# A change to a kernel

A Trainium2 kernel in raw Bass. Each change is traced through the code before it is run; then its result is given, and at the end why.

## The inputs

From the reference program:

~~~python
D_MODEL = 1024
BATCH = 1
SEQ = 1024
DEPTH = 1
DEC_BATCH = 8
DEC_SEQ = 8
PAST_LEN = 2048
PAGE_SIZE = 128
H_ATT = 8
DH_ATT = 64
H_IDX = 8
D_IDX = 64
TOPK_MAX = 256
Q_BLOCK = 128
LRU_W = 512
LRU_BLOCKS = 8
LRU_BS = LRU_W // LRU_BLOCKS
CONV_W = 4
LRU_C = 8.0
H_MEM = 4
DH_MEM = 128
N_MEM = 256
D_FF = 2816
N_BRANCH = 3
EPS = 1e-6
IN_SIZES = (H_ATT * DH_ATT, H_ATT * DH_ATT, H_ATT * DH_ATT, H_IDX * D_IDX, D_IDX, H_IDX,
            LRU_W, LRU_W, H_MEM * DH_MEM, N_BRANCH * D_MODEL)
D_IN = sum(IN_SIZES)
kernel_name = "hybrid_dsa_rglru_memxattn_macaron_step"
~~~

The reference program's inputs, by name, type and shape:

~~~text
x_prompt: float32 [1, 1024, 1024]
x_sample: float32 [8, 8, 1024]
cache_k: float32 [1, 160, 128, 8, 64]
cache_v: float32 [1, 160, 128, 8, 64]
cache_kidx: float32 [1, 160, 128, 64]
page_table: int32 [8, 16]
cache_mem_k: float32 [1, 8, 256, 4, 128]
cache_mem_v: float32 [1, 8, 256, 4, 128]
state_conv: float32 [1, 8, 3, 512]
state_h: float32 [1, 8, 512]
mem_prompt: float32 [1, 256, 1024]
norm_ffn1_g: float32 [1, 1024]
w_ffn1_in: float32 [1, 1024, 5632]
w_ffn1_out: float32 [1, 2816, 1024]
norm_mix_g: float32 [1, 1024]
w_in: float32 [1, 1024, 6728]
q_norm_g: float32 [1, 64]
k_norm_g: float32 [1, 64]
w_attn_o: float32 [1, 512, 1024]
conv_w: float32 [1, 4, 512]
conv_b: float32 [1, 512]
lru_wa: float32 [1, 8, 64, 64]
lru_ba: float32 [1, 512]
lru_wi: float32 [1, 8, 64, 64]
lru_bi: float32 [1, 512]
lru_lambda: float32 [1, 512]
w_lru_o: float32 [1, 512, 1024]
norm_mem_g: float32 [1, 1024]
w_mem_kv: float32 [1, 1024, 1024]
mem_q_norm_g: float32 [1, 128]
mem_k_norm_g: float32 [1, 128]
w_mem_o: float32 [1, 512, 1024]
w_out: float32 [1, 1024, 1024]
norm_ffn2_g: float32 [1, 1024]
w_ffn2_in: float32 [1, 1024, 5632]
w_ffn2_out: float32 [1, 2816, 1024]
~~~

## The kernel

This version passes the check below. Parts that the changes do not touch are left out, as marked.

~~~python
from contextlib import ExitStack, contextmanager
import numpy as np
import concourse.bass as bass
from concourse import mybir
F32 = mybir.dt.float32
F32R = mybir.dt.float32r
BF16 = mybir.dt.bfloat16
I32 = mybir.dt.int32
ALU = mybir.AluOpType
ACT = mybir.ActivationFunctionType
AX = mybir.AxisListType
P = 128
SEQ = 1024
DEC_B = 8
DEC_T = 8
NS = DEC_B * DEC_T
NT = SEQ + NS
D = 1024
KT = D // P
D_FF = 2816
H = 8
DH = 64
HD = H * DH
# ... lines 24 to 29 left out
N_MEM = 256
# ... lines 31 to 34 left out
TAKEN = -3e38
# ... lines 36 to 51 left out
    def at(self, name, shape, dt, offset):
        self.n += 1
        return self.nc.alloc_sbuf_tensor_at(f"{name}_{self.n}", shape, dt, offset=offset)
# ... lines 55 to 57 left out
    def sem(name):
        given.append(nc.alloc_semaphore(name=name))
        return given[-1]
# ... lines 61 to 64 left out
AT_W = AT_H + 2 * KT * NT * 4
AT_C = AT_W + 9 * 4096
AT_X = AT_C + 4096
AT_A = AT_X + KT * NT * 4
AT_END = 229344
AT_B = AT_END - 14592
def transposes_pe(pe, nc, jobs, ident, bank, ready, evicted, done):
    for n, job in enumerate(jobs):
        for sem, value in job["needs"]:
# ... lines 74 to 76 left out
        at = 0
# ... lines 78 to 82 left out
def transposes_evict(eng, copy, jobs, which, bank, done, evicted):
    for n, job in enumerate(jobs):
        if n % 2 != which:
            continue
# ... lines 87 to 97 left out
class Operands:
# ... lines 99 to 104 left out
    def __init__(self, sem, mem, bank, bank_t, x, gain, ones, ident, tag, first_bank, small, hi_order=HI_ORDER, lo_order=LO_ORDER):
        self.bank, self.bank_t, self.x, self.gain, self.ones, self.ident = bank, bank_t, x, gain, ones, ident
# ... lines 107 to 114 left out
        self.root = mem.at(f"op_root{tag}", [P, 9], F32, small)
# ... lines 116 to 122 left out
    def act_table(self, act):
        act.wait_ge(self.eps_set, 1)
        act.activation(self.root[:, 8:9], self.eps[:, 0:1], ACT.Sqrt)
    def act_root(self, act, s, squares):
# ... lines 127 to 129 left out
        out = act.activation(self.root[:, first:full], squares[:, first:full], ACT.Sqrt, bias=self.eps[:, 0:1],
                             scale=1.0 / D)
        if last > full:
            out = act.activation(self.root[0:NS, full:last], squares[0:NS, full:last], ACT.Sqrt,
                                 bias=self.eps[0:NS, 0:1], scale=1.0 / D)
        out.then_inc(self.rooted, 1)
    def dve_invert(self, dve, s):
# ... lines 137 to 139 left out
        out = dve.reciprocal(self.root[:, first:full], self.root[:, first:full])
        if last > full:
            out = dve.reciprocal(self.root[0:NS, full:last], self.root[0:NS, full:last])
        out.then_inc(self.inverted, 1)
    def dve_diag(self, dve, s, tiles=None):
# ... lines 145 to 148 left out
        for t in tiles or range(first, last):
            w = TT[t][1]
            dve.tensor_scalar(self.diag[0:w, t - first, 0:w], self.ident[0:w, 0:w], self.root[0:w, t:t + 1], None,
# ... lines 152 to 235 left out
class Feed:
# ... lines 237 to 239 left out
    def __init__(self, sem, mem, bank, bank_t, ops, x, raw, w_hi, w_lo, w_in, w_out, tag, start=FIRST, turned=0):
        self.bank, self.bank_t, self.ops, self.x = bank, bank_t, ops, x
        self.start, self.turned = start, turned
# ... lines 243 to 313 left out
    def high_part(self, act, p):
# ... lines 315 to 330 left out
        act.copy(self.ring_hi[(p + self.turned) % self.RING], self.source(p)).then_inc(self.high, 1)
    def low_part(self, pool, p):
        pool.wait_ge(self.high, p + 1)
        pool.tensor_tensor(self.ring_lo[(p + self.turned) % self.RING], self.source(p), self.ring_hi[(p + self.turned) % self.RING].bitcast(F32),
                           ALU.subtract).then_inc(self.low, 1)
    def out_low_part(self, dve, i, n):
        p = PIECES * i + 2 * OPS + n
        dve.wait_ge(self.high, p + 1)
        dve.tensor_tensor(self.ring_lo[(p + self.turned) % self.RING], self.source(p), self.ring_hi[(p + self.turned) % self.RING].bitcast(F32),
                          ALU.subtract).then_inc(self.low_out, 1)
    def last_low_part(self, dve, i, t):
        p = PIECES * i + OPS * t + A22
        if i < self.ROUNDS:
            dve.wait_ge(self.high, p + 1)
            dve.tensor_tensor(self.ring_lo[(p + self.turned) % self.RING], self.source(p),
                              self.ring_hi[(p + self.turned) % self.RING].bitcast(F32),
# ... lines 347 to 376 left out
    def product(self, pe, g, n):
# ... lines 378 to 396 left out
        hi, lo = self.ring_hi[(p + self.turned) % self.RING], self.ring_lo[(p + self.turned) % self.RING]
# ... lines 398 to 400 left out
    def down(self, pe, i, hooks, after=None):
# ... lines 402 to 405 left out
        def part(j, c, r, start, stop):
            p = PIECES * i + 14 + 2 * (j // 4) + r
            hi, lo = self.ring_hi[(p + self.turned) % self.RING], self.ring_lo[(p + self.turned) % self.RING]
# ... lines 409 to 468 left out
    def on_act(self, act, hooks, first_highs):
        for i in range(self.ROUNDS):
# ... lines 471 to 500 left out
            if turn:
# ... lines 502 to 507 left out
                continue
# ... lines 509 to 522 left out
        to, other = ((u2, s1), (self.gate(g, 0), s1), (u3, u2), (u2, u2), (self.up[:, w:2 * w], u3),
                     (self.up[:, 0:w], u3), (self.gate(g, 1), u2))[n]
# ... lines 525 to 533 left out
        at = slice(c * w, (c + 1) * w)
# ... lines 535 to 537 left out
    def add(self, dve, i, j):
# ... lines 539 to 542 left out
        to = self.x[:, j, t0:t0 + 2 * w].rearrange("p (c n) -> p c n", c=2)
# ... lines 544 to 546 left out
        dve.scalar_tensor_tensor(to, self.bank_t[:, b:b + 2, 0:w], 0.5, to, ALU.mult, ALU.add).then_inc(self.x_added, 1)
# ... lines 548 to 666 left out
def decoder_step(nc, I, O):
    ctx = ExitStack()
    with ctx:
        mem = Memory(nc)
        bank_t = ctx.enter_context(nc.psum_tensor("bank", [P, 8, 512], F32))
        bank = [bank_t[:, b, :] for b in range(8)]
# ... lines 673 to 678 left out
        ident = mem.at("ident", [P, P], F32, AT_C)
        ones = mem.at("ones", [P, P], F32, AT_C + 512)
        ones_half = mem.at("ones_half", [P, P], F32, AT_C + 1024)
        ident16 = mem.at("ident16", [P, P], BF16, AT_C + 1536)
        par = mem.at("par", [P, N_ROWS], F32, AT_C + 1792)
        def column(name, k=0, n=1):
            return par[:, ROWS[name] + k:ROWS[name] + k + n]
        misc = dict(cb=mem.at("cb", [P, P], F32, AT_C + 2208), cb16=mem.at("cb16", [P, P], BF16, AT_C + 2720),
                    t8=mem.at("t8", [P, DEC_T], F32, AT_C + 2976), cb8=mem.at("cb8", [NS, DEC_T], F32, AT_C + 3008),
                    b8=mem.at("b8", [NS, NS], F32, AT_C + 3040),
                    spread=mem.at("spread", [P, 2 * NS], F32, AT_C + 3296))
        bias = mem.at("bias", [P, 36 * P], BF16, AT_B)
# ... lines 691 to 697 left out
        with phase(nc) as sem:
            ops1 = Operands(sem, mem, bank, bank_t, x, column("g_ffn1", 0, KT), ones, ident, "_ffn1", 7, AT_C + 3808)
            feed1 = Feed(sem, mem, bank, bank_t, ops1, x, raw, w_hi, w_lo, I["w_ffn1_in"][0], I["w_ffn1_out"][0],
                         "_ffn1")
            (set_sp, set_between, set_pool, set_boxes, set_pe_hooks, set_act, set_act_hooks, set_dve,
             set_dve_hooks, set_first_highs) = setup_and_feed(nc, sem, mem, bank, feed1, x, ident, ones, ones_half, ident16, par, misc, I)
# ... lines 704 to 707 left out
            mix_sp, mix_pool, mix_pe, mix_act, mix_dve, mix_next, last_values = mixing_inputs(
                nc, sem, mem, bank, feed1, norm_mix, x, x_kept, h_hi, h_lo, raw, w_hi, w_lo, ident, I, O, scratch,
                bias, bias_s, rep, misc, column, m_hi, m_lo)
# ... lines 711 to 752 left out
        rq = mem.at("rq", [P, 8, 12], F32, AT_B - 512)
        with phase(nc) as sem:
            kh_sp, kh_pool, kh_pe, kh_act, kh_dve, kh_after = keys_and_heads(
                nc, sem, mem, bank, ident, ones, column, raw, w_hi, w_lo, qT, kT, qmT, mkT, mv, rq, I, O, scratch,
                mix_next, m_hi, m_lo, last_values)
            ops2 = Operands(sem, mem, bank, bank_t, x, column("g_ffn2", 0, KT), ones, ident, "_ffn2", 6, AT_C + 3904,
                            PLAIN_ORDER, PLAIN_ORDER)
            feed2 = Feed(sem, mem, bank, bank_t, ops2, x, raw, w_hi, w_lo, I["w_ffn2_in"][0], I["w_ffn2_out"][0],
# ... lines 761 to 763 left out
            att_sp, att_pool, att_pe, att_act, att_dve, att_prefetch, att_stack = attention(
                nc, sem, mem, bank, bank_t, ident, ident16, qT, kT, qmT, mkT, mv, rq, bias, bias_s, rep, I, O, mg_tail,
# ... lines 766 to 813 left out
def setup_and_feed(nc, sem, mem, bank, feed, x, ident, ones, ones_half, ident16, par, misc, I):
# ... lines 815 to 820 left out
    ssq = mem.at("set_ssq", [P, 9], F32, AT_C + 4032)
# ... lines 822 to 831 left out
    turned = sem("turned")
# ... lines 833 to 842 left out
    jobs = []
    for t, (t0, w) in enumerate(TT):
        for half in range(2):
            jobs.append(dict(
# ... lines 847 to 850 left out
    jobs[0]["needs"].append((made, 3))
    jobs.insert(8, dict(src=[prow[:, :]], dst=par[:, :], psum=lambda b: b[:, 0:N_ROWS],
# ... lines 853 to 856 left out
    def turn(pe, n):
        job = jobs[n]
# ... lines 859 to 862 left out
        at = 0
# ... lines 864 to 867 left out
        mm.then_inc(turned, 1)
    def evict(eng, copy, n):
        job = jobs[n]
        eng.wait_ge(turned, n + 1)
        copy(job["dst"], job["psum"](slot(n))).then_inc(evicted if n < 9 else late_evicted, 1)
    def square(act, t):
# ... lines 874 to 878 left out
        act.activation(junk, xin[t][0:w, :].rearrange("p (k n) -> p k n", k=KT), ACT.Square,
                       accum_out=ssq[0:w, t:t + 1]).then_inc(squared, 1)
# ... lines 881 to 893 left out
    def on_pool(pool):
        pool.memset(ident[:, :], 0.0).then_inc(cleared, 1)
        pool.memset(ident16[:, :], 0.0).then_inc(cleared, 1)
        pool.memset(ones[:, :], 1.0).then_inc(made, 1)
        pool.wait_ge(cleared, 2)
        for m in (ident, ident16):
# ... lines 900 to 983 left out
    def constants(dve):
# ... lines 985 to 990 left out
        for e in range(2):
            dve.tensor_copy(misc["spread"][DH:DH + H, e * NS:(e + 1) * NS].rearrange("p (h t) -> p h t", h=H),
                            ident[DH:DH + H, DH:DH + H].unsqueeze(2).to_broadcast([H, H, DEC_T]))
# ... lines 994 to 1001 left out
def results(nc, sem, mem, bank, feed, x, ident, O):
    early = mem.at("rows_early", [P, D], F32, AT_A + 13312)
    rows = mem.at("rows", [P, 5, D], F32, AT_H)
    turned, evicted = sem("y_turned"), [sem("y_evicted_act"), sem("y_evicted_dve")]
# ... lines 1006 to 1014 left out
    def turn(pe, b, t, half):
# ... lines 1016 to 1018 left out
        mm.then_inc(turned, 1)
# ... lines 1020 to 1026 left out
    def late_evicted(eng, m):
        if by[m]:
            eng.wait_ge(evicted[1], sum(by[:m + 1]))
        else:
            eng.wait_ge(evicted[0], N0 + m + 1 - sum(by[:m + 1]))
    def late_turn(pe, m):
        for before in range(m - 1, -1, -1):
# ... lines 1034 to 1047 left out
    def act_hooks(act, i, t, n):
        if t == 0 and n == 2 and FROM <= i < FROM + N0:
# ... lines 1050 to 1052 left out
            act.wait_ge(turned, i - FROM + 1)
            act.copy(early[:, half * 512:(half + 1) * 512], bank[2][:, :]).then_inc(evicted[0], 1)
    def late_evict(eng, copy, m, me):
        t, half = LATE[m]
        w = TT[t][1]
        if by[m] == me:
            eng.wait_ge(turned, N0 + m + 1)
# ... lines 1060 to 1081 left out
class NormBehind:
    EARLY_AT = 12
    SUM_AT = 19
    def __init__(self, sem, mem, bank, feed, x, gain, ones, hi, lo, tag):
# ... lines 1086 to 1090 left out
        self.eps = mem.at(f"neps{tag}", [P, 1], F32, AT_C + 4000)
# ... lines 1092 to 1146 left out
    def act_root(self, act, c):
# ... lines 1148 to 1150 left out
        act.activation(self.rs[:, t0:t0 + w], self.bank[c][:, 0:w], ACT.Sqrt, bias=self.eps[:, 0:1],
                       scale=1.0 / D).then_inc(self.rooted, 1)
# ... lines 1153 to 1203 left out
class Indexer:
    def __init__(self):
        self.order = [2, 3, 4, 5, 6, 7, "S"]
        window = {2: (15, 19), 3: (20, 27), 4: (29, 38), 5: (41, 53), 6: (55, 69), 7: (71, 87)}
        self.jobs = []
        self.slots = {}
        self.of_block = {}
        for i in self.order[:-1]:
            keys = (i + 1) * P
            mine = [(i, h, k0, min(512, keys - k0)) for h in range(H) for k0 in range(0, keys, 512)]
            a, b = window[i]
            self.of_block[i] = range(len(self.jobs), len(self.jobs) + len(mine))
            for n, job in enumerate(mine):
                self.slots.setdefault(a + n * (b - a) // len(mine), []).append(len(self.jobs))
                self.jobs.append(job)
# ... lines 1219 to 1224 left out
def bias_at(i):
    return i * (i + 1) // 2 * P
def mixing_inputs(nc, sem, mem, bank, feed, norm, x, x_kept, h_hi, h_lo, raw, w_hi, w_lo, ident, I, O, scratch, bias, bias_s, rep, misc, column, m_hi, m_lo):
# ... lines 1228 to 1240 left out
    at = AT_X
# ... lines 1242 to 1255 left out
    qi_s = place("qi_s", [P, DEC_B, 2, H, DEC_T], F32, 2 * DEC_B * NS * 4)
# ... lines 1257 to 1261 left out
    kk_lo = place("kk_lo", [P, SEQ], F32R, SEQ * 4)
    qq = place("qq", [P, H, P], F32R, H * P * 4)
    kw_rows = place("kw_rows", [P, 9, DH + H], F32, 9 * (DH + H) * 4)
# ... lines 1265 to 1315 left out
    qq_by = qq[:, :, :].rearrange("p (j e) c -> p e j c", e=2)
# ... lines 1317 to 1499 left out
    def on_pe(pe):
# ... lines 1501 to 1510 left out
        def sample_dots(job):
            b = job % DEC_B
            pe.wait_ge(kx_copied, job + 1)
            if job == 0:
                pe.wait_ge(qi_placed, 2 * H)
# ... lines 1516 to 1541 left out
        def prompt_dots(m):
            i, h, k0, w = ix.jobs[m]
# ... lines 1544 to 1550 left out
            pe.matmul(out, qq[:, h, :], kk_hi[:, k0:k0 + w], start=True, stop=False)
            pe.matmul(out, qq[:, h, :], kk_lo[:, k0:k0 + w], start=False, stop=True).then_inc(dots, 1)
        def turn_v(n):
            j = units[n][1]
            pe.wait_ge(evicted, 3 * (n + 1))
            if j == 0:
                pe.wait_ge(relued, len(ix.jobs))
# ... lines 1558 to 1601 left out
        for q, (n, c) in enumerate(order):
# ... lines 1603 to 1620 left out
            if n == EARLY and c == 0:
# ... lines 1622 to 1627 left out
                pe.matmul(bank[7][:, 0:NS], misc["spread"][DH:DH + H, :],
                          kw[DH:DH + H, SEQ:NT], start=True, stop=True).then_inc(kw_turned, 1)
# ... lines 1630 to 1657 left out
    def on_act(act):
# ... lines 1659 to 1678 left out
        def evict(q):
# ... lines 1680 to 1703 left out
            elif kind == "v":
                if j == 0 and c == 0:
                    act.wait_ge(summed, len(ix.jobs))
# ... lines 1707 to 1716 left out
        def lru_sigmoids(j):
# ... lines 1718 to 1720 left out
            for m in range(6):
# ... lines 1722 to 1724 left out
                act.activation((gr, ig)[g][:, t0:t0 + w], bank[6 + m % 2][:, 0:w], ACT.Sigmoid,
                               bias=column(("ba", "bi")[g], j)).then_inc(gated, 1)
            act.wait_ge(lam, 2)
            act.wait_ge(gated, 6 * j + 6)
            act.activation(pw[:, :], gr[:, :], ACT.Exp, scale=sp4[:, 7, j:j + 1]).then_inc(powers, 1)
            act.activation(th[:, :], gr[:, :], ACT.Tanh, scale=sp4[:, 6, j:j + 1]).then_inc(powers, 1)
# ... lines 1731 to 1733 left out
        def memory_square(t):
# ... lines 1735 to 1738 left out
            act.activation(xp[:, 0:D], m_in(t), ACT.Square, accum_out=m_sum[:, t:t + 1]).then_inc(m_squared, 1)
        def memory_root():
            act.wait_ge(m_squared, 2)
            act.activation(m_sum[:, 2:4], m_sum[:, 0:2], ACT.Sqrt, bias=norm.eps[:, 0:1], scale=1.0 / D
                           ).then_inc(m_rooted, 1)
        def memory_scale():
            act.wait_ge(m_inverted, 1)
            for t in range(2):
                act.activation(m_in(t), m_in(t), ACT.Copy, scale=m_sum[:, 4 + t:5 + t]).then_inc(m_scaled, 1)
        def memory_high(g):
            act.wait_ge(m_turned, g + 1)
            for k in range(2):
                act.activation(m_hi[:, 2 * g + k, :], bank[6 + g % 2][:, k * N_MEM:(k + 1) * N_MEM], ACT.Copy,
                               scale=column("g_mem", 2 * g + k)).then_inc(m_high, 1)
# ... lines 1753 to 1772 left out
        for q, (n, c) in enumerate(order):
# ... lines 1774 to 1781 left out
            if n == EARLY and c == 0:
                for t, (a, rows) in enumerate(TT):
                    act.wait_ge(kw_turned, t + 1)
                    act.copy(kw_rows[0:rows, t, :], bank[3 + t % 4][0:rows, 0:DH + H]).then_inc(kw_copied, 1)
# ... lines 1786 to 1814 left out
            for m in ix.slots.get(q, []):
                w2 = ix.jobs[m][3]
# ... lines 1817 to 1820 left out
                i = ix.jobs[m][0]
                if m == ix.of_block[i][-1] and i < 7:
                    stack_high(i + 1)
            if (n, c) == (6, 0):
                act.wait_ge(lam, 1)
                act.activation(sp4[:, 1, :], sp4[:, 0, :], ACT.Exp, scale=-1.0).then_inc(lam1, 1)
# ... lines 1827 to 1853 left out
    def on_dve(dve):
# ... lines 1855 to 1861 left out
        scale = H ** -0.5 * DH ** -0.5
# ... lines 1863 to 1865 left out
        dve.tensor_scalar(kw_rows[:, 0:8, DH:DH + H], kw_rows[:, 0:8, DH:DH + H], scale, None,
# ... lines 1867 to 1869 left out
        for b in range(DEC_B):
            for e in range(2):
                rows = slice(e * NS, (e + 1) * NS)
                dve.scalar_tensor_tensor(wsel[rows, b, e, 8 * b:8 * b + 8], bank[7][rows, 8 * b:8 * b + 8], scale,
                                         misc["t8"][rows, :], ALU.mult, ALU.mult).then_inc(wsel_made, 1)
        for i in range(2):
            if i:
                dve.memset(bias[:, bias_at(i):bias_at(i) + i * P], 0.0)
            dve.tensor_copy(bias[:, bias_at(i) + i * P:bias_at(i + 1)], cb16[:, :])
        dve.wait_ge(kk_high, 1)
        dve.tensor_copy(kk_hi[DH:P, :], kk_hi[0:DH, :]).then_inc(kk_low, 1)
        for e in range(2):
            dve.tensor_tensor(kk_lo[e * DH:(e + 1) * DH, :], kw[0:DH, 0:SEQ], kk_hi[0:DH, :].bitcast(F32),
# ... lines 1883 to 1892 left out
        for h in range(H):
# ... lines 1894 to 1958 left out
        def scan(j):
            dve.wait_ge(driven, 2 * j + 2)
            a0 = pw[:, SEQ:NT].rearrange("p (b t) -> p b t", b=DEC_B)[:, :, 0]
            b0 = ig[:, SEQ:NT].rearrange("p (b t) -> p b t", b=DEC_B)[:, :, 0]
            then(dve.tensor_tensor(h0a[:, :], a0, par_columns(column("h0", 0, 32), j), ALU.mult))
            then(dve.tensor_tensor(b0, b0, h0a[:, :], ALU.add))
# ... lines 1965 to 1990 left out
        def add_head(i, m):
            _, h, k0, w = ix.jobs[m]
            dst = S[:, (i + 1) % 2, k0:k0 + w]
# ... lines 1994 to 1997 left out
            else:
                dve.wait_ge(summed, m - (ix.of_block[i][-1] + 1 - ix.of_block[i][0]) // H + 1)
# ... lines 2000 to 2017 left out
        for at_p, p in enumerate(ix.order):
# ... lines 2019 to 2022 left out
            for r_ in range(rounds):
# ... lines 2024 to 2027 left out
                after(dve.match_replace(scores, top8[0:rows, :], scores, TAKEN))
# ... lines 2029 to 2033 left out
            dst = bias_s[:, :] if p == "S" else bias[:, bias_at(p):bias_at(p + 1)]
            after(dve.tensor_scalar(dst, scores, BARRED * 1.25, BIG, ALU.is_gt, ALU.mult))
        dve.memset(rep[:, DEC_B * NS:DEC_B * NS + 16], 0.0)
        for b in range(DEC_B):
            dve.tensor_scalar(rep[:, b * NS:(b + 1) * NS].rearrange("p (h t) -> p h t", h=H),
                              t8[0:NS, :].unsqueeze(1).to_broadcast([NS, H, DEC_T]), b8[:, 8 * b:8 * b + 1], None,
                              ALU.mult)
    return on_sp, on_pool, on_pe, on_act, on_dve, (N + 2) % 3, last_values
def keys_and_heads(nc, sem, mem, bank, ident, ones, column, raw, w_hi, w_lo, qT, kT, qmT, mkT, mv, rq, I, O, scratch, first_slot, m_hi, m_lo, last_values):
# ... lines 2043 to 2045 left out
    at = AT_X + 8192
# ... lines 2047 to 2136 left out
    def on_pe(pe):
        def w(which, u):
            return lambda k: which[:, place_of(u), k * P:(k + 1) * P]
        def keys(u):
# ... lines 2141 to 2186 left out
        keys(0)
        keys(1)
# ... lines 2189 to 2191 left out
        for u in range(2, 4):
            keys(u)
# ... lines 2194 to 2230 left out
    def on_act(act, first_stack):
# ... lines 2232 to 2275 left out
        for c, (t0, w_) in enumerate(CH):
            act.activation(ks[:, t0:t0 + w_], bank[c][0:KR, 0:w_], ACT.Sqrt, bias=eps[0:KR, 0:1]
# ... lines 2278 to 2296 left out
        for g in range(2):
            act.activation(mk_rs[:, 2 * g:2 * g + 2, :].rearrange("p h n -> p (h n)"), bank[g][:, :],
                           ACT.Sqrt, bias=eps[:, 0:1], scale=1.0 / P).then_inc(mk_rooted, 1)
# ... lines 2300 to 2305 left out
        act.activation(qr[:, :], qs[:, SEQ:NT], ACT.Sqrt, bias=eps[0:QR, 0:1]).then_inc(q_rooted, 1)
        copy_values(0)
        act.wait_ge(q_turned, 1)
        act.activation(qt[:, 0:8, :], bank[3][:, 0:8 * QR].rearrange("p (t h) -> p t h", h=QR), ACT.Sqrt,
                       bias=eps[:, 0:1]).then_inc(qt_rooted, 1)
# ... lines 2311 to 2316 left out
    def on_dve(dve):
# ... lines 2318 to 2358 left out
        dve.reciprocal(rq[:, :, :], qt[:, 0:8, :]).then_inc(rq_made, 1)
# ... lines 2360 to 2366 left out
    after = dict(keys_normed=(k_normed, 12), first_query=(q_gained, 1),
                 queries_gained=(q_gained, 8), sample_queries=(q_normed, 8), heads_summed=(summed, N),
                 products_done=(ready, 8), mem_values=(copied, 8), mem_rows_copied=(mk_copied, 2),
                 roots_made=(rq_made, 1), even_rows_stored=(stored[0], 64), odd_rows_stored=(stored[1], 64),
# ... lines 2371 to 2374 left out
def attention_plan():
    jobs = []
    for h in range(H):
        jobs += [("att", i, h) for i in (0, 7, 1, 6, 2, 5, 3, 4)] + [("mem", h % 2 * 4 + i, h // 2) for i in range(4)]
# ... lines 2379 to 2401 left out
    n = len(jobs)
    add("queries", 0)
    add("keys", 0)
    for s in range(n + 3):
        if s < n:
            add("scores", s)
        if 0 <= s - 3:
            kind, i, h = jobs[s - 3]
            if kind == "att" and i == 4 and h % 2 == 1:
# ... lines 2411 to 2418 left out
        if 0 <= s - 1 < n:
            kind, i, h = jobs[s - 1]
            blocks = i + 1 if kind == "att" else 2
            for g in range(0, blocks, 4):
                add("turn", s - 1, g, min(4, blocks - g))
        if s < n:
            add("exp", s)
            following = s // 12 + 1
            if s % 12 == 8 and following < H:
                add("keys", following)
            for e in slots[s % 12]:
                add(e[0], s // 12, *e[1:])
            if s % 12 == 7 and following < H:
                add("queries", following)
    return jobs, plan
def attention(nc, sem, mem, bank, bank_t, ident, ident16, qT, kT, qmT, mkT, mv, rq, bias, bias_s, rep, I, O, tail, heads):
    jobs, plan = attention_plan()
    at = AT_X + 8192
    def place(name, shape, dt, size):
        nonlocal at
        t = mem.at(name, shape, dt, at)
        at += (size + 31) // 32 * 32
        assert at <= AT_B - 512, (name, at - AT_B)
        return t
    GP, KG = 4, 3
    UP, GROUPS = PAGES + 2, PAGES // GP
    kt_two = mem.at("kt_two", [P, 2, GP, 4, P], F32, AT_H + 12 * NT * 4)
    v_ring = mem.at("v_ring", [P, UP, 512], F32, AT_W)
    vp = place("vp", [P, 2, 8, P], F32, 8192)
    qq = place("q_stack", [P, SEQ], F32R, 4096)
    kk_hi = place("k_high", [P, SEQ], F32R, 4096)
    kk_lo = place("k_low", [P, SEQ], F32R, 4096)
    kt_third = place("kt_third", [P, GP, 4, P], F32, 12288)
    kt_of = [kt_two[:, 0, :, :, :], kt_two[:, 1, :, :, :], kt_third[:, :, :, :]]
    pb = place("pb", [P, 2, SEQ], F32, 8192)
    pt = place("pt", [P, 8, P], F32, 4096)
    ps = place("ps", [P, PAST + DEC_T], F32, (PAST + DEC_T) * 4)
    pts = place("pts", [P, (PAGES + 1) * NS + 16], F32, ((PAGES + 1) * NS + 16) * 4)
    qbd = place("qbd", [P, DEC_B * NS + 16], F32, 2048 + 64)
    qbd4 = qbd[:, 0:DEC_B * NS].rearrange("p (b j n) -> p b j n", b=DEC_B, j=4)
    qmbd = place("qmbd", [P, DEC_B, 4, 32], F32, 4096)
    o_sb = place("o_sb", [P, 8, P], F32, 4096)
    o_m = place("o_m", [P, 4, P], F32, 2048)
    os_ = place("os", [P, P], F32, P * 4)
    om_ = place("om", [32, 512], F32, 2048)
    vn = place("vn", [DEC_T, 512], F32, 2048)
    mks = place("mks", [P, 4, N_MEM], F32, 4096)
    pm = mem.at("pm", [32, N_MEM], F32, AT_C + 2208)
    ptm = mem.at("ptm", [P, 2, 32], F32, AT_C + 2208 + 1024)
# ... lines 2468 to 2473 stand in the diff
    vp_in = [sem("vp_in0"), sem("vp_in1")]
    q_high, q_low, k_high, k_low = sem("stack_q_high"), sem("stack_q_low"), sem("stack_k_high"), sem("stack_k_low")
    k_in = [sem(f"k_in{i}") for i in range(KG)]
    mk_in = sem("mk_in")
    v_in = [sem(f"v_in{i}") for i in range(3)]
    vn_in = sem("vn_in")
# ... lines 2480 to 2485 stand in the diff
    used5, freed5 = sem("used5"), sem("freed5")
    tail_clear = sem("tail_clear")
    s_max, s_exp, s_inv, s_norm = sem("s_max"), sem("s_exp"), sem("s_inv"), sem("s_norm")
    m_max, m_exp, m_inv, m_norm = sem("m_max"), sem("m_exp"), sem("m_inv"), sem("m_norm")
    turn_of = {entry: turn for entry, turn in plan if turn is not None}
    use_of = {}
    for entry, _ in plan:
        if entry[0] in ("sc", "msc", "pv", "mpv"):
            use_of[entry] = len(use_of)
    last_of = {}
    for s_, job_ in enumerate(jobs):
        last_of[job_[0], job_[2] if job_[0] == "att" else s_ // 12] = s_
    def kept(s):
        what, i, h = jobs[s]
        if what == "att":
            return o_sb[:, i, h % 2 * DH:(h % 2 + 1) * DH]
        return o_m[:, i % 4, :]
    def root(s):
# ... lines 2504 to 2509 stand in the diff
        blocks = jobs[s][1] + 1 if jobs[s][0] == "att" else 2
        g = (blocks - 1) // 4 * 4
        return turn_of[("turn", s, g, blocks - g)]
    def turns_of(s):
        blocks = jobs[s][1] + 1 if jobs[s][0] == "att" else 2
        return [turn_of[("turn", s, g, min(4, blocks - g))] for g in range(0, blocks, 4)]
    def evict(eng, copy, me, entry, turn):
        if turn is None or turn % 2 != me:
            return
        b = turn_bank[me]
        eng.wait_ge(turned, turn + 1)
        kind = entry[0]
        if kind == "turn":
            _, s, g, w = entry
            if s >= 1:
                eng.wait_ge(valued, s)
            copy(pt[:, g:g + w, :], b[:, 0:w * P].rearrange("p (g n) -> p g n", n=P)).then_inc(evicted[me], 1)
        elif kind == "oturn":
            _, s, g = entry
            what, i, h = jobs[s]
            dst = qT[:, h // 2, g * 512:(g + 1) * 512] if what == "att" else qmT[:, h, (i - 3) * P:(i + 1) * P]
            copy(dst, b).then_inc(evicted[me], 1)
        elif kind == "pt":
            _, b_, g = entry
            if b_ >= 1:
                eng.wait_ge(used5, use_of[("pv", b_ - 1)] + 1)
            if g < 4:
                copy(pts[:, 4 * g * NS:(4 * g + 4) * NS].rearrange("p (g j c) -> p g j c", g=4, j=4),
                     b.rearrange("p (g j c) -> p g j c", g=4, j=4)[:, :, :, 0:16]).then_inc(evicted[me], 1)
            else:
                eng.wait_ge(tail_clear, 1)
                copy(pts[0:DEC_T, PAGES * NS:(PAGES + 1) * NS].rearrange("p (j c) -> p j c", j=4),
                     b[0:DEC_T, 0:P].rearrange("p (j c) -> p j c", j=4)[:, :, 0:16]).then_inc(evicted[me], 1)
        elif kind == "mpt":
            if entry[1] >= 1:
                eng.wait_ge(used5, use_of[("mpv", entry[1] - 1)] + 1)
            copy(ptm[:, :, :], b[:, 0:64].rearrange("p (g n) -> p g n", g=2)).then_inc(evicted[me], 1)
        elif kind == "ot":
            b_ = entry[1]
# ... lines 2549 to 2557 left out
    def after_heads(eng, name):
        eng.wait_ge(*heads[name])
    def page(sp, b, u):
        at = b * PAGES + u
# ... lines 2562 to 2577 left out
    def on_sp(sp):
        v_rows = O["new_v_prompt"][0, 0].rearrange("(t p) h d -> p t (h d)", p=P)
        def values_of(j):
            if j == 0:
                after_heads(sp, "heads_summed")
            if j >= 2:
                sp.wait_ge(valued, last_of["att", 2 * j - 3] + 1)
# ... lines 2585 to 2595 left out
        for b in range(DEC_B):
# ... lines 2597 to 2606 left out
            else:
                after_heads(sp, "products_done")
            for v in range(UP):
# ... lines 2610 to 2616 left out
                if v == 0:
                    if b == 0:
                        after_heads(sp, "even_rows_stored")
                        after_heads(sp, "odd_rows_stored")
                    sp.dma_start(vn[:, :], O["new_v_sample"][0][b].rearrange("t h d -> t (h d)")
                                 ).then_inc(vn_in, 16)
            if b == 0:
                after_heads(sp, "mem_stored")
                sp.dma_start(mks[:, :, :], I["cache_mem_k"][0][b]).then_inc(mk_in, 16)
            keys_of(b, GROUPS - 1, pages)
    def on_pool(pool):
        after_heads(pool, "sample_queries")
        pool.memset(qbd[:, :], 0.0).then_inc(built0, 1)
        pool.memset(qmbd[:, :, :, :], 0.0).then_inc(built0, 1)
        pool.wait_ge(built0, 2)
        for j in range(4):
            for e in range(2):
                h = 2 * j + e
                r = slice(e * DH, (e + 1) * DH)
                if h:
                    pool.wait_ge(built, h)
                pool.tensor_copy(qbd4[r, :, j, e * 8:e * 8 + 8],
                                 qT[r, j, SEQ:NT].rearrange("p (b t) -> p b t", b=DEC_B)).then_inc(built, 1)
        pool.wait_ge(built, H)
        for h in range(H_MEM):
            pool.tensor_copy(qmbd[:, :, h, h * 8:h * 8 + 8],
                             qmT[:, h, SEQ:NT].rearrange("p (b t) -> p b t", b=DEC_B)).then_inc(built, 1)
    def on_pe(pe):
        after_heads(pe, "mem_rows_copied")
        after_heads(pe, "sample_queries")
        for entry, turn in plan:
            kind, s = entry[0], entry[1]
            if kind == "merge":
                tail.pe(pe, s)
            if turn is not None and turn >= 2:
                wait_turn(pe, turn - 2)
            if turn == 1 or kind == "values" and s == 0:
                after_heads(pe, "mem_values")
            tb = turn_bank[turn % 2] if turn is not None else None
            if kind == "scores":
# ... lines 2657 to 2663 stand in the diff
                    mm = pe.matmul(bank[b0][:, 0:N_MEM], qmT[:, h, i * P:(i + 1) * P], mkT[:, h, :],
                                   start=True, stop=True)
                else:
                    keys = (i + 1) * P
                    if i == 0:
                        pe.wait_ge(k_low, 2 * (h + 1))
                        pe.wait_ge(q_low, h + 1)
                    for c, k0 in enumerate(range(0, keys, 512)):
# ... lines 2672 to 2680 stand in the diff
                pe.wait_ge(exped, s + 1)
                for q in range(w):
                    mm = pe.transpose(tb[:, q * P:(q + 1) * P], pb[:, s % 2, (g + q) * P:(g + q + 1) * P],
                                      ident[:, :])
                mm.then_inc(turned, 1)
            elif kind == "values":
                what, i, h = jobs[s]
                for t in turns_of(s):
                    wait_turn(pe, t)
                if what == "att" and i == 0:
                    pe.wait_ge(vp_in[h // 2 % 2], 16 * (h // 4 + 1))
                if s >= 1:
                    pe.wait_ge(normed, s)
                if what == "att":
                    for j in range(i + 1):
                        mm = pe.matmul(bank[6][:, 0:DH], pt[:, j, :], vp[:, h // 2 % 2, j, h % 2 * DH:(h % 2 + 1) * DH],
                                       start=(j == 0), stop=(j == i))
                else:
                    for j in range(2):
                        mm = pe.matmul(bank[6][:, 0:P], pt[:, j, :], mv[:, j, h * P:(h + 1) * P],
                                       start=(j == 0), stop=(j == 1))
                mm.then_inc(valued, 1)
            elif kind == "oturn":
                pe.wait_ge(normed, s + 1)
                o = o_sb[:, 4 * entry[2]:4 * entry[2] + 4, :] if jobs[s][0] == "att" else o_m
                for q in range(4):
                    mm = pe.transpose(tb[:, q * P:(q + 1) * P], o[:, q, :], ident[:, :])
                mm.then_inc(turned, 1)
            elif kind == "sc":
                _, b, g = entry
                if use_of[entry]:
                    pe.wait_ge(freed5, use_of[entry])
                if b == 0 and g == 0:
                    pe.wait_ge(built, 12)
                w = 512 if g < 4 else DEC_T
                if g < GROUPS:
                    n = GROUPS * b + g
                    pe.wait_ge(k_in[n % KG], 16 * GP * (n // KG + 1))
                for j in range(4):
# ... lines 2720 to 2722 left out
                for j in range(4):
                    a = (4 * b + j) * 16
                    to = bank[5][32 * j:32 * j + 32, 0:w]
                    if g < GROUPS:
                        keys = kt_of[n % KG][:, :, j, :]
                        to = to.rearrange("p (u n) -> p u n", u=GP)
                    else:
                        keys = kT[:, j, SEQ + 8 * b:SEQ + 8 * b + 8]
                    mm = pe.matmul(to, qbd[:, a:a + 32], keys, start=False, stop=True, tile_position=(0, 32 * j))
# ... lines 2732 to 2739 left out
            elif kind == "pt":
# ... lines 2741 to 2748 left out
                mm.then_inc(turned, 1)
# ... lines 2750 to 2766 left out
            elif kind == "ot":
                pe.wait_ge(s_norm, s + 1)
                pe.transpose(tb[:, 0:P], os_[:, :], ident[:, :]).then_inc(turned, 1)
            elif kind == "mpt":
# ... lines 2771 to 2773 left out
                mm.then_inc(turned, 1)
# ... lines 2775 to 2782 left out
            elif kind == "mot":
                pe.wait_ge(m_norm, s + 1)
                for j in range(4):
                    mm = pe.transpose(tb[:, j * 32:(j + 1) * 32], om_[:, j * P:(j + 1) * P], ident[0:32, 0:32])
                mm.then_inc(turned, 1)
    def halves(h):
        e = h % 2
        return h // 2, slice(e * DH, (e + 1) * DH), slice((1 - e) * DH, (2 - e) * DH)
    def queries_high(act, h):
        j, rows, _ = halves(h)
        if h:
            act.wait_ge(scored, last_of["att", h - 1] + 1)
        if h == 1:
            after_heads(act, "queries_gained")
        act.copy(qq[rows, :], qT[rows, j, 0:SEQ]).then_inc(q_high, 1)
    def keys_high(act, h):
        j, rows, other = halves(h)
        act.copy(kk_hi[rows, :], kT[rows, j, 0:SEQ]).then_inc(k_high, 1)
        act.copy(kk_hi[other, :], kT[rows, j, 0:SEQ]).then_inc(k_high, 1)
    def first_stack(act):
        after_heads(act, "keys_normed")
        after_heads(act, "first_query")
        queries_high(act, 0)
        keys_high(act, 0)
    def on_act(act):
        for entry, turn in plan:
            kind, s = entry[0], entry[1]
            if kind == "merge":
                tail.act(act, s)
            if kind == "queries" and s > 0:
                queries_high(act, s)
            if kind == "keys" and s > 0:
                keys_high(act, s)
            evict(act, act.copy, 0, entry, turn)
            if kind == "exp":
                what, i, h = jobs[s]
                b0 = 2 * (s % 2)
                keys = (i + 1) * P if what == "att" else N_MEM
                act.wait_ge(maxed, s + 1)
                if s >= 2:
# ... lines 2823 to 2828 stand in the diff
            elif kind == "sc":
                _, b, g = entry
                w = 512 if g < 4 else DEC_T
                act.wait_ge(used5, use_of[entry] + 1)
                if b >= 1:
                    act.wait_ge(turned, turn_of[("pt", b - 1, 4)] + 1)
                act.copy(ps[:, g * 512:g * 512 + w], bank[5][:, 0:w]).then_inc(freed5, 1)
            elif kind == "soft":
                act.wait_ge(s_max, s + 1)
                if s >= 1:
                    act.wait_ge(s_inv, s)
                act.activation(ps[:, :], ps[:, :], ACT.Exp, bias=st[:, 0:1], accum_out=st[:, 1:2]).then_inc(s_exp, 1)
            elif kind == "msc":
                act.wait_ge(m_max, s + 1)
                if s >= 1:
                    act.wait_ge(turned, turn_of[("mpt", s - 1)] + 1)
                act.activation(pm[:, :], bank[5][0:32, 0:N_MEM], ACT.Exp, bias=st[0:32, 3:4],
                               accum_out=st[0:32, 4:5]).then_inc(m_exp, 1)
                act.wait_ge(m_exp, s + 1)
                act.sem_inc(freed5, 1)
    def on_dve(dve):
        def stack_low(h):
            j, rows, other = halves(h)
            dve.wait_ge(q_high, h + 1)
            dve.tensor_tensor(qq[other, :], qT[rows, j, 0:SEQ], qq[rows, :].bitcast(F32),
                              ALU.subtract).then_inc(q_low, 1)
            dve.wait_ge(k_high, 2 * h + 1)
            dve.tensor_tensor(kk_lo[rows, :], kT[rows, j, 0:SEQ], kk_hi[rows, :].bitcast(F32),
                              ALU.subtract).then_inc(k_low, 1)
# ... lines 2858 to 2863 stand in the diff
                tail.dve(dve, s)
            if kind == "keys":
                stack_low(s)
                if s == 0:
                    dve.memset(pts[:, PAGES * NS:(PAGES + 1) * NS + 16], 0.0).then_inc(tail_clear, 1)
            evict(dve, dve.tensor_copy, 1, entry, turn)
            if kind == "scores":
                what, i, h = jobs[s]
                b0 = 2 * (s % 2)
                keys = (i + 1) * P if what == "att" else N_MEM
# ... lines 2874 to 2882 stand in the diff
                what, i, h = jobs[s]
                w = DH if what == "att" else P
                dve.wait_ge(exped, s + 1)
                dve.reciprocal(rinv[:, s % 4:s % 4 + 1], rsum[:, s % 4:s % 4 + 1]).then_inc(inverted, 1)
                dve.wait_ge(valued, s + 1)
                dve.wait_ge(inverted, s + 1)
                if what == "att" and h >= 2 and h % 2 == 0 and i == 0:
                    dve.wait_ge(turned, turn_of[("oturn", last_of["att", h - 1], 1)] + 1)
                if what == "mem" and i % 4 == 0 and s >= 12:
                    dve.wait_ge(turned, turn_of[("oturn", last_of["mem", s // 12 - 1], 0)] + 1)
                if s == 0:
                    after_heads(dve, "even_rows_stored")
                    after_heads(dve, "odd_rows_stored")
                dve.tensor_scalar(kept(s), bank[6][:, 0:w], rinv[:, s % 4:s % 4 + 1], None, ALU.mult
                                  ).then_inc(normed, 1)
            elif kind == "smax":
                dve.wait_ge(freed5, use_of[("sc", s, 4)] + 1)
                if s >= 1:
                    dve.wait_ge(s_exp, s)
                dve.tensor_reduce(st[:, 0:1], ps[:, :], AX.X, ALU.max, negate=True).then_inc(s_max, 1)
            elif kind == "msc":
                dve.wait_ge(used5, use_of[entry] + 1)
                dve.tensor_reduce(st[0:32, 3:4], bank[5][0:32, 0:N_MEM], AX.X, ALU.max,
                                  negate=True).then_inc(m_max, 1)
            elif kind == "pv":
                dve.wait_ge(s_exp, s + 1)
                dve.reciprocal(st[:, 2:3], st[:, 1:2]).then_inc(s_inv, 1)
                dve.wait_ge(s_inv, s + 1)
                dve.wait_ge(used5, use_of[entry] + 1)
                if s >= 1:
                    dve.wait_ge(turned, turn_of[("ot", s - 1)] + 1)
                dve.tensor_scalar(os_[:, :], bank[5][:, 0:P], st[:, 2:3], None, ALU.mult).then_inc(s_norm, 1)
                dve.wait_ge(s_norm, s + 1)
                dve.sem_inc(freed5, 1)
            elif kind == "mpv":
                dve.wait_ge(m_exp, s + 1)
                dve.reciprocal(st[0:32, 5:6], st[0:32, 4:5]).then_inc(m_inv, 1)
                dve.wait_ge(m_inv, s + 1)
                dve.wait_ge(used5, use_of[entry] + 1)
                if s >= 1:
                    dve.wait_ge(turned, turn_of[("mot", s - 1)] + 1)
                dve.tensor_scalar(om_[:, :], bank[5][0:32, :], st[0:32, 5:6], None, ALU.mult).then_inc(m_norm, 1)
                dve.wait_ge(m_norm, s + 1)
                dve.sem_inc(freed5, 1)
    n_turns = sum(turn is not None for _, turn in plan)
    tail.bind(dict(
        keys_scored=(scored, last_of["att", H - 1] + 1),
        pages_used=(used5, use_of[("sc", DEC_B - 1, GROUPS)] + 1),
        values_used=(used5, use_of[("mpv", DEC_B - 1)] + 1),
        values_freed=(freed5, use_of[("mpv", DEC_B - 1)] + 1),
        before_last_exped=(exped, len(jobs) - 1), exped=(exped, len(jobs)), valued=(valued, len(jobs)),
        turned=(turned, n_turns), act_evicted=(evicted[0], (n_turns + 1) // 2), dve_evicted=(evicted[1], n_turns // 2)))
    return on_sp, on_pool, on_pe, on_act, on_dve, prefetch, first_stack
EARLY_PRODUCTS = 2
def merge(nc, sem, mem, bank, feed, x, raw, w_hi, w_lo, qT, qmT, x_kept, I, scratch):
    FOUR = 4 * NT * 4
    LATE = AT_X + 8192 + 45056
    o_hi = [mem.at(f"mo_hi{br}", [P, 4, NT], F32R, at) for br, at in enumerate((AT_H + 3 * FOUR, AT_A, AT_H))]
    o_lo = [mem.at(f"mo_lo{br}", [P, 4, NT], F32R, at) for br, at in enumerate((LATE, LATE + FOUR, AT_H + FOUR))]
    oy = mem.at("oy", [P, 4, NT], F32, AT_X + 16384)
    gate = mem.at("gate", [P, 2, NT], F32, LATE + 2 * FOUR)
    gated = mem.at("gated", [P, 2, CW], F32, LATE + 2 * FOUR + 2 * NT * 4)
    m = mem.at("m", [P, KT, NT], F32, AT_X)
    m_hi = mem.at("m_hi2", [P, KT, NT], F32R, AT_A)
    m_lo = mem.at("m_lo2", [P, KT, NT], F32R, AT_H + 2 * FOUR)
    x2 = mem.at("x2", [P, 4, 576], F32, AT_A + 2 * FOUR)
    WIDE = [(0, 512), (512, 288), (800, 288)]
    sq = [mem.at(f"mg_sq{c}", [P, w], F32, AT_A + at) for c, ((_, w), at) in enumerate(zip(WIDE, (62976, 65024, 66176)))]
    branches = [("w_lru_o", oy), ("w_attn_o", qT), ("w_mem_o", qmT)]
    gate_of = [1, 0, 2]
    order = [1, 3, 5, 0, 2, 4]
    of_attention = {}
    def after_attention(eng, name):
        eng.wait_ge(*of_attention[name])
    loaded = [sem(f"mg_loaded{i}") for i in range(3)]
    high, low, ready = sem("mg_high"), sem("mg_low"), sem("mg_ready")
    y_in, gate_in = sem("y_in"), [sem("gate_in0"), sem("gate_in1")]
    o_high, o_low = sem("o_high"), sem("o_low")
    taken, added = sem("mg_taken"), sem("mg_added")
    m_high, m_low, done = sem("m_high"), sem("m_low"), sem("wo_done")
    x_in = [sem(f"x_in{i}") for i in range(4)]
    w_out = I["w_out"][0].rearrange("(k p) n -> p k n", p=P)
    N1, N2 = 12, 2 * KT
    N = N1 + N2
    ITEMS = 6 * N1
    def ready_after(n):
        return 6 * (n + 1) if n < N1 else ITEMS + last_of[n - N1] + 1
    ops = feed.ops
    squared, added_squares, summed = sem("mg_squared"), sem("mg_added_squares"), sem("mg_summed")
# ... lines 2972 to 2975 left out
    last_of = [max(i for i, u_ in enumerate(unit_of) if u_ == u) for u in range(N2)]
    def on_sp(sp):
# ... lines 2978 to 2985 left out
        after_attention(sp, "keys_scored")
# ... lines 2987 to 2990 left out
        for n in range(N):
            if n >= 3:
                sp.wait_ge(low, n - 2)
            if n >= N1:
# ... lines 2995 to 3001 left out
                if u >= 4:
                    sp.wait_ge(done, last_of[u - 4] + 1)
                t0, w = HV[late]
                sp.dma_start(x2[:, u % 4, 0:2 * w], x_kept[:, j, t0:t0 + 2 * w]).then_inc(x_in[u % 4], 16)
                continue
# ... lines 3007 to 3027 left out
    def branch_product(pe, q):
# ... lines 3029 to 3033 left out
        if q in (2, 3, 4, 5):
            after_attention(pe, ("values_freed", "before_last_exped", "exped", "act_evicted")[q - 2])
# ... lines 3036 to 3174 left out
    def on_dve(dve):
        def split(br):
            if br == 1:
                after_attention(dve, "turned")
# ... lines 3179 to 3285 left out
OUTS = [("y_prompt", (1, SEQ, D)), ("y_sample", (DEC_B, DEC_T, D)), ("new_k_prompt", (1, 1, SEQ, H, DH)),
        ("new_v_prompt", (1, 1, SEQ, H, DH)), ("new_kidx_prompt", (1, 1, SEQ, DH)),
        ("new_mem_k_prompt", (1, 1, N_MEM, H_MEM, P)), ("new_mem_v_prompt", (1, 1, N_MEM, H_MEM, P)),
        ("new_conv_prompt", (1, 1, 3, LRU_W)), ("new_h_prompt", (1, 1, LRU_W)),
        ("new_k_sample", (1, DEC_B, DEC_T, H, DH)), ("new_v_sample", (1, DEC_B, DEC_T, H, DH)),
# ... lines 3291 to 3307 left out
~~~

## The check

Each version is built for the chip and then run in the instruction-level simulator with its race detector on. The run must end, and the outputs must be finite and agree with the reference within bounds. A version can fail by a data race, a semaphore race, a deadlock, NaN or inf, wrong values, a read of memory that it has not written, or a refusal by the build. The simulator fills memory that was never written with NaN and refuses most reads of bytes that still belong to an earlier tile.

## Change 1, to the kernel above

~~~diff
--- before.py
+++ after.py
@@ -2468,6 +2468,7 @@
     stats = place("stats", [P, 16], F32, 64)
     nm, rsum, rinv, top = stats[:, 0:4], stats[:, 4:8], stats[:, 8:12], stats[:, 12:16]
     st = mem.at("st", [P, 8], F32, AT_C + 3552)
+    neg_rq = mem.at("neg_rq", [P, 8, H], F32, AT_C + 2208 + 1024)
     table = mem.at("table2", [1, DEC_B * PAGES], I32, AT_C + 3584)
     turn_bank = [bank[4], bank[7]]
     table_in = sem("table_in")
@@ -2480,6 +2481,7 @@
     built0, built = sem("qbd_zero"), sem("qbd_built")
     scored, topped, maxed = sem("scored"), sem("topped"), sem("maxed")
     exped, inverted = sem("exped"), sem("inverted")
+    root_negated = sem("root_negated")
     valued, normed = sem("valued"), sem("normed")
     turned = sem("turned2")
     evicted = [sem("turn_act"), sem("turn_dve")]
@@ -2504,6 +2506,8 @@
         what, i, h = jobs[s]
         at_h = h if what == "att" else H + h
         return rq[:, i, at_h:at_h + 1]
+    def scores_read(s):
+        return (maxed, s + 1) if jobs[s][0] == "att" else (exped, s + 1)
     def wait_turn(eng, turn):
         eng.wait_ge(evicted[turn % 2], turn // 2 + 1)
     def last_turn(s):
@@ -2657,7 +2661,7 @@
                 what, i, h = jobs[s]
                 b0 = 2 * (s % 2)
                 if s >= 2:
-                    pe.wait_ge(exped, s - 1)
+                    pe.wait_ge(*scores_read(s - 2))
                 if what == "mem":
                     if s == 8:
                         after_heads(pe, "queries_gained")
@@ -2672,9 +2676,7 @@
                         w = min(512, keys - k0)
                         out = bank[b0 + c][:, 0:w]
                         pe.matmul(out, qq[:, i * P:(i + 1) * P], kk_hi[:, k0:k0 + w], start=True, stop=False)
-                        pe.matmul(out, qq[:, i * P:(i + 1) * P], kk_lo[:, k0:k0 + w], start=False, stop=False)
-                        mm = pe.matmul(out, ident16[:, :], bias[:, bias_at(i) + k0:bias_at(i) + k0 + w], start=False,
-                                       stop=True)
+                        mm = pe.matmul(out, qq[:, i * P:(i + 1) * P], kk_lo[:, k0:k0 + w], start=False, stop=True)
                 mm.then_inc(scored, 1)
             elif kind == "turn":
                 _, s, g, w = entry
@@ -2823,6 +2825,10 @@
                     act.wait_ge(turned, last_turn(s - 2) + 1)
                 if s >= 4:
                     act.wait_ge(inverted, s - 3)
+                if what == "att":
+                    act.activation(pb[:, s % 2, 0:keys], pb[:, s % 2, 0:keys], ACT.Exp, bias=nm[:, s % 4:s % 4 + 1],
+                                   scale=-1.0, accum_out=rsum[:, s % 4:s % 4 + 1]).then_inc(exped, 1)
+                    continue
                 act.activation(pb[:, s % 2, 0:keys], bank_t[:, b0:b0 + 2, :].rearrange("p b n -> p (b n)")[:, 0:keys],
                                ACT.Exp, bias=nm[:, s % 4:s % 4 + 1], scale=root(s),
                                accum_out=rsum[:, s % 4:s % 4 + 1]).then_inc(exped, 1)
@@ -2858,6 +2864,8 @@
             dve.wait_ge(k_high, 2 * h + 2)
             dve.tensor_tensor(kk_lo[other, :], kT[rows, j, 0:SEQ], kk_hi[rows, :].bitcast(F32),
                               ALU.subtract).then_inc(k_low, 1)
+        after_heads(dve, "roots_made")
+        dve.tensor_scalar(neg_rq[:, :, :], rq[:, :, 0:H], -1.0, None, ALU.mult).then_inc(root_negated, 1)
         for entry, turn in plan:
             kind, s = entry[0], entry[1]
             if kind == "merge":
@@ -2874,9 +2882,18 @@
                 dve.wait_ge(scored, s + 1)
                 if s >= 4:
                     dve.wait_ge(exped, s - 3)
+                if what == "att":
+                    if s == 0:
+                        dve.wait_ge(root_negated, 1)
+                    if s >= 2:
+                        dve.wait_ge(turned, last_turn(s - 2) + 1)
+                    dve.tensor_tensor_reduce(pb[:, s % 2, 0:keys], bank_t[:, b0:b0 + 2, :].rearrange(
+                        "p b n -> p (b n)")[:, 0:keys], bias[:, bias_at(i):bias_at(i) + keys], neg_rq[:, i, h:h + 1],
+                        -TAKEN, ALU.add, ALU.min, nm[:, s % 4:s % 4 + 1]).then_inc(maxed, 1)
+                    continue
                 dve.tensor_reduce(top[:, s % 4:s % 4 + 1], bank_t[:, b0:b0 + 2, :].rearrange(
                     "p b n -> p (b n)")[:, 0:keys], AX.X, ALU.max, negate=True).then_inc(topped, 1)
-                dve.wait_ge(topped, s + 1)
+                dve.wait_ge(topped, sum(job_[0] == "mem" for job_ in jobs[:s + 1]))
                 dve.tensor_tensor(nm[:, s % 4:s % 4 + 1], top[:, s % 4:s % 4 + 1], root(s),
                                   ALU.mult).then_inc(maxed, 1)
             elif kind == "values":
~~~

### Trace

1. The hunks, in order.
 - `neg_rq`, [P, 8, H] F32, is placed at `AT_C + 2208 + 1024`.
 - A semaphore `root_negated` is added.
 - `scores_read(s)` returns maxed for "att" jobs and exped for "mem" jobs.
 - PE "scores" waits on `scores_read(s - 2)`.
 - The ident16 × bias matmul is removed, and the kk_lo matmul carries stop=True.
 - ACT "exp" for att runs in place on `pb` with scale -1 and bias nm.
 - DVE fills `neg_rq` from `rq` before its plan loop.
 - DVE "scores" for att runs `tensor_tensor_reduce` from PSUM and bias into `pb` and nm. The topped wait now counts mem jobs only.

2. Arithmetic. Is the new form the same softmax? The old path put qk + bias in PSUM, took the maximum, and used exp(root·x − root·max). The new call takes the two tensors with add, a per-partition scale `neg_rq[:, i, h:h + 1]`, a start of `-TAKEN` = 3e38 and min. Read as (qk + bias)·(−root), its minimum is −root·max, which is nm. ACT then computes exp(−pb + nm), the same value. Only one tensor input is PSUM, the other is SBUF bias, which meets the VectorE rule in the Trainium skill on PSUM. The question closes, on that reading of the operands.

3. PSUM reuse. Jobs s and s+2 share banks 2·(s%2) and the next one. For s=2, job 0 is att and PE waits maxed ≥ 1, which the DVE read of bank 0 raises. For s=10, job 8 is mem and PE waits exped ≥ 9, raised by the ACT read of PSUM. Each job raises maxed once and exped once, so the counts hold. At s=95 job 93 is mem and exped ≥ 94. This closes.

4. `pb`. DVE now writes pb[:, s%2] for att. At s=2 it waits turned ≥ last_turn(0)+1, so the PE transposes of job 0 are done, and they themselves followed exped. ACT reads after maxed ≥ s+1. nm slot s%4 is guarded by exped ≥ s−3. For topped, at s=8 the sum is 1 and one increment has been made; at s=95 it is 32 of 32. No cycle shows: turns of s−2 stand before DVE needs them, and PE gets there without maxed of s. This closes.

5. `neg_rq` bytes. Who else owns them? 8·8·4 = 256 bytes from AT_C + 3232 to AT_C + 3488. A few lines above the addition stands `ptm = mem.at("ptm", [P, 2, 32], F32, AT_C + 2208 + 1024)`: 2·32·4 = 256 bytes from AT_C + 3232. The two cover the same bytes on all 128 partitions. `neg_rq` is filled once, and read by every att job of heads 0 to 7, s = 0 to 91.

6. When is `ptm` written? `evict` for "mpt" does `copy(ptm[:, :, :], ...)`. The plan adds the slot entries with `add(e[0], s // 12, *e[1:])`, so sample 0 is served during s = 0..11, while heads 1 to 7 still lie ahead. From s=12 at the latest, DVE would use memory-attention probabilities, nonnegative numbers, as its scale instead of −root. The sign then turns, and the min picks masked keys. Those values are finite and wrong. There is no second fill of `neg_rq`, so the damage is sure.

7. Is that overlap also unordered? The earlier reads are ordered: ACT's exp s waits maxed s+1 before its later mpt copy. The next read, at s+1, waits only scored ≥ s+2. PE can issue those scores without waiting for the eviction of mpt, which is awaited two turns later of the same parity, or by mpv. So if mpt stands in a step followed by an att job and ACT evicts it, the write and the read are unordered. The slot table is in lines left out. If mpt and mpv both sit in the last four steps of a round, mpv's wait orders it. Turns per round come to 16 for prompt and memory jobs, 1 memory oturn and 8 for the sample (25, or 27 on odd heads), if the hidden slots hold one of each. The evicting engine then alternates.

8. `bias` lifetime. Formerly PE read bias, so scored covered the read. Now DVE reads it after scored, and maxed covers it, no longer scored. Who reuses those bytes? In `merge`, gate is at LATE + 2·FOUR = AT_X + 53248 + 34816, with AT_A = AT_X + 34816, so at AT_A + 53248, and it is 8704 bytes long. Bias is 9216 bytes at AT_END − 14592. The sq tiles reach AT_A + 67328; if that is near AT_END = 229344, AT_A is about 162016, bias begins about AT_A + 52736, and gate lies inside it.

9. What lets the merge in? `after_attention(sp, "keys_scored")` waits `(scored, last_of["att", H - 1] + 1)`, which is s=91, so scored ≥ 92. The diff leaves it alone. DVE's read of bias for job 91 (i=4, elements 1280 to 1920, bytes 2560 to 3840) starts only after the same increment. A DMA on SP released there into gate (bias + 512 onward, slot 0 to +4864) would have nothing ordering it behind that read. The DMA's own lines, 2987 to 2990, are left out, so the destination is not proved. Yet scored was just the event that freed bias in the old code, and oy needs the stacks it also frees.

10. Remaining places. `rq` is waited for by `after_heads(dve, "roots_made")`. `root_negated` has one increment and its wait at s=0, so the fill is ordered with the first read. `continue` on ACT and DVE skips only the same entry's other branch. nm is written by DVE before maxed, and rsum is guarded by inverted ≥ s−3. These close.

11. Weighing. The shared 256 bytes are certain to spoil the outputs from head 1 on. The same change may also leave accesses with too weak an order, which the hidden lines decide: DVE's read of `neg_rq` against the ACT write of `ptm`, and DVE's read of bias against a load freed by keys_scored. A race detector would report either during the run, before the comparison of outputs. The forecast is a failure, most likely a data race, with wrong values as the close alternative if the hidden lines order both.

Verdict before the run: it fails with a data race (chance of passing: 3 in 100).

### Result

The version read memory that it had not written, or went out of bounds.

~~~text
RuntimeError: Attempt to read data for sbuf tensor neg_rq_177_22504 (id: 182) accessed memory that's potentially conflicting with
  - ptm_174_22501 (line 54, 
~~~

## Trying a fix

Steps 5 and 6 found it: `neg_rq_177_22504` (id 182) conflicts with `ptm_174_22501`, both at `AT_C + 2208 + 1024`; the message is cut after line 54. Negating `rq`'s attention columns in place needs no bytes. Step 9's `keys_scored` must also cover DVE's bias read, through `maxed`.

~~~diff
--- before.py
+++ after.py
@@ -2469,5 +2469,4 @@
     nm, rsum, rinv, top = stats[:, 0:4], stats[:, 4:8], stats[:, 8:12], stats[:, 12:16]
     st = mem.at("st", [P, 8], F32, AT_C + 3552)
-    neg_rq = mem.at("neg_rq", [P, 8, H], F32, AT_C + 2208 + 1024)
     table = mem.at("table2", [1, DEC_B * PAGES], I32, AT_C + 3584)
     turn_bank = [bank[4], bank[7]]
@@ -2866,5 +2865,5 @@
                               ALU.subtract).then_inc(k_low, 1)
         after_heads(dve, "roots_made")
-        dve.tensor_scalar(neg_rq[:, :, :], rq[:, :, 0:H], -1.0, None, ALU.mult).then_inc(root_negated, 1)
+        dve.tensor_scalar(rq[:, :, 0:H], rq[:, :, 0:H], -1.0, None, ALU.mult).then_inc(root_negated, 1)
         for entry, turn in plan:
             kind, s = entry[0], entry[1]
@@ -2889,5 +2888,5 @@
                         dve.wait_ge(turned, last_turn(s - 2) + 1)
                     dve.tensor_tensor_reduce(pb[:, s % 2, 0:keys], bank_t[:, b0:b0 + 2, :].rearrange(
-                        "p b n -> p (b n)")[:, 0:keys], bias[:, bias_at(i):bias_at(i) + keys], neg_rq[:, i, h:h + 1],
+                        "p b n -> p (b n)")[:, 0:keys], bias[:, bias_at(i):bias_at(i) + keys], rq[:, i, h:h + 1],
                         -TAKEN, ALU.add, ALU.min, nm[:, s % 4:s % 4 + 1]).then_inc(maxed, 1)
                     continue
@@ -2944,5 +2943,5 @@
     n_turns = sum(turn is not None for _, turn in plan)
     tail.bind(dict(
-        keys_scored=(scored, last_of["att", H - 1] + 1),
+        keys_scored=(maxed, last_of["att", H - 1] + 1),
         pages_used=(used5, use_of[("sc", DEC_B - 1, GROUPS)] + 1),
         values_used=(used5, use_of[("mpv", DEC_B - 1)] + 1),
~~~

`rq` already lives through attention, and its columns 0 to 7 are now read only by the attention scores, so no tile shares the scale's bytes. Memory jobs read columns 8 to 11, untouched. `maxed` reaches 92 after DVE's last attention read of `bias`, and that read follows `scored` 92, so the stacks stay covered. The remaining risk is a reader of `rq` or another reuse of `bias` in left-out lines, or rounding; a pass is likelier than not. Chance of passing: 77 in 100.

The patched version passed the check.

The run confirms that the read is accepted and the outputs agree; the patched version was not run on a chip. It cures the shared bytes. The `keys_scored` hunk was not tested alone and rests on left-out load lines; it gives up overlap between those loads and DVE's last bias read. "no tile shares the scale's bytes" is too wide: `merge` places `o_lo[1]` over `rq` if `AT_A` is near step 8's estimate; `split(1)`, whose body is left out, first waits for `turned`, which comes after the last reads of `rq` in the printed lines.

## Why change 1 failed

The check's own rule decides: the simulator refuses most reads of bytes that still belong to another tile, this one included, however well the accesses are ordered. Before the change `root(s)` read `rq` in its own bytes, and no scale stood where the memory attention's transposes go. By the code, a chip would be harmed too: it would read the transposed exponentials of the memory attention as the scale and give wrong numbers (not run).

The trace in hindsight. Steps 5 and 6 reached the cause; step 11 misread how it would be reported. It assumed that the run goes on to the race detector or the comparison: "A race detector would report either during the run". The check states that the simulator "refuses most reads of bytes that still belong to an earlier tile", and step 5 had already shown two names on one address. The overlap of step 5 is sure, while the unordered access of step 7 hangs on the slot table, so the refused read should have ranked first.

Step 6 calls what `ptm` holds "memory-attention probabilities"; these are exponentials, divided by their sum only at "mpv". Step 7's "waits only scored ≥ s+2" is false: DVE also waits on `exped` and, since the change, on `turned`. Both count events of earlier jobs, so they do not order the read after an mpt eviction placed in step s.

Step 9 was right to doubt `keys_scored=(scored, ...)`: DVE's last read of `bias` starts only after that count, and the patched version waits on `maxed` instead. Whether a load released there reaches those bytes hangs on left-out lines, and no run tested the old count alone. The kernel before the change was protected because PE's read of `bias` ended before `scored` rose.

To carry over. When a change places a tensor at a fixed offset, compare its byte range and lifetime with every tensor placed there; if another name is written over its bytes between their fill and their last read, this simulator refuses most such reads before values are compared.
